# A change to a kernel

A Trainium2 kernel in Tile for eight cores. Each change is traced through the code before it is run; then its result is given, and at the end why.

## The inputs

From the reference program:

~~~python
D_MODEL = 1024
BATCH = 1
SEQ = 256
DEPTH = 1
RNN_WIDTH = 512
RNN_BLOCKS = 8
RNN_BLOCK = RNN_WIDTH // RNN_BLOCKS
RNN_CONV = 4
RG_C = 8.0
NSA_HEADS = 8
NSA_KV_HEADS = 2
HEAD_DIM = 64
NSA_GROUP = NSA_HEADS // NSA_KV_HEADS
NSA_WIDTH = NSA_HEADS * HEAD_DIM
KV_WIDTH = NSA_KV_HEADS * HEAD_DIM
N_NSA_BRANCHES = 3
CMP_LEN = 32
CMP_STRIDE = 16
CMP_HIDDEN = 128
SEL_LEN = 64
SEL_TOPK = 16
WINDOW = 512
Q_BLOCK = 128
SC_WIDTH = 512
SC_CONV = 3
N_MIXERS = 3
N_GROUPS = 4
EXPERTS_PER_GROUP = 8
N_EXPERTS = N_GROUPS * EXPERTS_PER_GROUP
EXPERT_HIDDEN = 256
TOPK_IN_GROUP = 2
IN_SPLITS = (RNN_WIDTH, RNN_WIDTH, NSA_WIDTH) + (KV_WIDTH,) * 6 + (NSA_HEADS * N_NSA_BRANCHES,) + (SC_WIDTH,) * 3 + (N_MIXERS * D_MODEL,)
IN_WIDTH = sum(IN_SPLITS)
RMS_EPS = 1e-6
NEG_INF = -1e30
FORCE_SCORE = 1e6
kernel_name = 'hybrid_rglru_nsa_shortconv_hmoe'
~~~

The reference program's inputs, by name, type and shape, before any split over the cores:

~~~text
x: bfloat16 [1, 256, 1024]
mix_norm: bfloat16 [1, 1024]
w_in: bfloat16 [1, 1024, 6936]
rnn_conv_w: bfloat16 [1, 4, 512]
rnn_conv_b: bfloat16 [1, 512]
rg_wa: bfloat16 [1, 8, 64, 64]
rg_ba: bfloat16 [1, 8, 64]
rg_wx: bfloat16 [1, 8, 64, 64]
rg_bx: bfloat16 [1, 8, 64]
rg_lambda: bfloat16 [1, 512]
cmp_pe: bfloat16 [1, 2, 32, 64]
cmp_w1: bfloat16 [1, 2, 2048, 128]
cmp_b1: bfloat16 [1, 2, 128]
cmp_w2: bfloat16 [1, 2, 128, 64]
cmp_b2: bfloat16 [1, 2, 64]
q_norm: bfloat16 [1, 64]
k_norm: bfloat16 [1, 3, 64]
sc_conv_w: bfloat16 [1, 3, 512]
w_rnn_out: bfloat16 [1, 512, 1024]
w_nsa_out: bfloat16 [1, 512, 1024]
w_sc_out: bfloat16 [1, 512, 1024]
w_out: bfloat16 [1, 1024, 1024]
ffn_norm: bfloat16 [1, 1024]
router_group_w: bfloat16 [1, 1024, 4]
router_group_b: bfloat16 [1, 4]
router_expert_w: bfloat16 [1, 1024, 32]
router_expert_b: bfloat16 [1, 32]
exp_w_gate: bfloat16 [1, 32, 1024, 256]
exp_w_up: bfloat16 [1, 32, 1024, 256]
exp_w_down: bfloat16 [1, 32, 256, 1024]
~~~

## The kernel

This version passes the check below.

~~~python
from concourse import mybir, bass
from concourse.masks import make_identity
F = mybir.dt.float32
B = mybir.dt.bfloat16
ACT = mybir.ActivationFunctionType
ALU = mybir.AluOpType
AX = mybir.AxisListType
SH = ("core_a", "core_b", "hbm")
GROUP = [list(range(8))]
EPS = 1e-6
def input_shard_spec():
    return {
        "rnn_conv_w": (None, None, SH), "rnn_conv_b": (None, SH),
        "rg_wa": (None, SH, None, None), "rg_ba": (None, SH, None),
        "rg_wx": (None, SH, None, None), "rg_bx": (None, SH, None),
        "rg_lambda": (None, SH), "sc_conv_w": (None, None, SH),
        "w_rnn_out": (None, None, SH), "w_nsa_out": (None, None, SH),
        "w_sc_out": (None, None, SH), "w_out": (None, None, SH),
        "cmp_w1": (None, None, SH, None), "ffn_norm": (None, SH), "router_group_w": (None, SH, None),
        "router_expert_w": (None, SH, None),
        "exp_w_gate": (None, SH, None, None), "exp_w_up": (None, SH, None, None),
        "exp_w_down": (None, SH, None, None),
    }
def kernel(tc, ins, outs):
    nc = tc.nc
    V, S, G, T = nc.vector, nc.scalar, nc.gpsimd, nc.tensor
    out = outs[0]
    w_in = ins["w_in"][0]
    pid = nc.sync.partition_id()
    grp = pid // 4
    sync = mybir.DependencyInfo(mybir.DependencyClass.Sync, mybir.DependencyReason.DATA)
    def after(ins_, *others):
        for o in others:
            tc.add_manual_dep(ins_.ins, o.ins.name, sync, reason="queue depth")
    with tc.sbuf_pool(name="sb", bufs=1) as sb, tc.psum_pool(name="ps", bufs=8) as pp:
        ET = mybir.EngineType
        order = tc.manual_schedule(engines={ET.Activation, ET.SP, ET.PE, ET.DVE})
        order.__enter__()
        def tile(shape, dt, name):
            return sb.tile(shape, dt, name=name)
        def ps(name, dt=F):
            return pp.tile([128, 512 if dt == F else 1024], dt, name=name, tag="bank", uniquify=True)
        LNEXP, TANH, SQRT = "natural_log_exp_and_others", "exp_and_others", "sqrt_and_others"
        I32 = mybir.dt.int32
        DEPTH = 3.6
        chain = []
        def load(out_, in_, *deps, depth=DEPTH):
            d = nc.sync.dma_start(out=out_, in_=in_)
            esz = 1
            for n_ in out_.shape:
                esz *= n_
            run = out_.shape[-1] * 2
            cost = max(0.06, esz * 2 / (330e3 if run >= 512 else 180e3))
            tot = cost
            for prev, pcst in reversed(chain):
                tot += pcst
                if tot > depth:
                    after(d, prev)
                    break
            after(d, *deps)
            chain.append((d, cost))
            return d
        x_t = tile([128, 2, 1024], B, "x_t")
        for a in range(2):
            load(x_t[:, a], ins["x"][0, 128 * a:128 * a + 128])
        idb = tile([128, 128], B, "idb")
        with tc.high_priority():
            make_identity(nc, idb[:])
        oneb = tile([128, 128], B, "oneb")
        V.memset(oneb[:], 1.0)
        junkb = tile([128, 512], B, "junkb")
        V.memset(junkb[:], 0.0)
        onef = tile([128, 128], F, "onef")
        V.memset(onef[:], 1.0)
        blk = tile([128, 128], F, "blk")
        V.memset(blk[:], 0.0)
        V.memset(blk[0:64, 0:64], 1.0)
        V.memset(blk[64:128, 64:128], 1.0)
        mneg = tile([128, 128], B, "mneg")
        V.memset(mneg[:], 0.0)
        ups = tile([128, 128], B, "ups")
        V.memset(ups[:], 1.0)
        mc = tile([128, 2, 15], F, "mc")
        V.memset(mc[:], 0.0)
        anym = tile([128, 2], F, "anym")
        V.memset(anym[:], 1.0)
        epst = tile([128, 1], F, "epst")
        V.memset(epst[:], EPS)
        kc2 = tile([128, 2, 304], B, "kc2")
        V.memset(kc2[:, :, 288:304], 0.0)
        ci = tile([128, 259], B, "ci")
        V.memset(ci[:, 0:3], 0.0)
        pidv = nc.vector.partition_id()
        G.affine_select(out=mneg[:], in_=mneg[:], compare_op=ALU.is_ge, fill=-1e30, base=0, pattern=[[-1, 128]], channel_multiplier=1)
        G.affine_select(out=mc[:], in_=mc[:], compare_op=ALU.is_ge, fill=-1e30, base=-31, pattern=[[128, 2], [-16, 15]], channel_multiplier=1)
        G.affine_select(out=anym[:], in_=anym[:], compare_op=ALU.is_ge, fill=0.0, base=-31, pattern=[[128, 2]], channel_multiplier=1)
        G.affine_select(out=ups[:], in_=ups[:], compare_op=ALU.is_gt, fill=0.0, base=0, pattern=[[1, 128]], channel_multiplier=-1)
        PE2 = tile([64, 2, 64], B, "PE2")
        PR = tile([16, 128], B, "PR")
        V.memset(PR[:], 0.0)
        gcol = tile([128, 8], B, "gcol")
        S.dma_start(out=gcol[:], in_=ins["mix_norm"][0].rearrange("(p k) -> p k", p=128))
        S.dma_start(out=PE2[:], in_=ins["cmp_pe"][0].rearrange("a l d -> (a l) d").unsqueeze(1).to_broadcast([64, 2, 64]))
        S.preload_act_table_set(LNEXP)
        S.dma_start(out=PR[8:9, :].rearrange("r (b d) -> r b d", b=2), in_=ins["q_norm"][:, :].unsqueeze(1).to_broadcast([1, 2, 64]))
        S.dma_start(out=PR[9:10, :], in_=ins["k_norm"][0, 1:3].rearrange("(o a) d -> o (a d)", o=1))
        G.dma_start(out=PR[0:4, 0:64], in_=ins["rnn_conv_w"][0])
        G.dma_start(out=PR[1:4, 64:128], in_=ins["sc_conv_w"][0])
        G.dma_start(out=PR[4:5, 0:64], in_=ins["rnn_conv_b"][:, :])
        G.dma_start(out=PR[5:6, 0:64], in_=ins["rg_ba"][0])
        G.dma_start(out=PR[6:7, 0:64], in_=ins["rg_bx"][0])
        G.dma_start(out=PR[7:8, 0:64], in_=ins["rg_lambda"][:, :])
        G.dma_start(out=PR[10:11, 0:64], in_=ins["k_norm"][0, 0:1])
        G.dma_start(out=PR[11:13, 0:64], in_=ins["cmp_b2"][0])
        G.dma_start(out=PR[13:15, :], in_=ins["cmp_b1"][0])
        wab = tile([64, 2, 64], B, "wab")
        G.dma_start(out=wab[:, 0], in_=ins["rg_wa"][0, 0])
        G.dma_start(out=wab[:, 1], in_=ins["rg_wx"][0, 0])
        ioti = tile([128, 256], I32, "ioti")
        G.iota(ioti[:], pattern=[[1, 256]], base=1, channel_multiplier=0)
        wk = w_in.rearrange("(p k) c -> p k c", p=128)
        def load_cols(t, specs):
            for dst, off, n in specs:
                load(t[:, :, dst:dst + n], wk[:, :, off:off + n] if isinstance(off, int) else wk[:, :, bass.ds(off, n)])
        w_cv = tile([128, 8, 256], B, "w_cv")
        load_cols(w_cv, [(0, 1536, 256)])
        cw1 = tile([128, 2, 4, 128], B, "cw1")
        load(cw1[0:64], ins["cmp_w1"][0].rearrange("a (l d) f -> d a l f", d=64))
        w_qk = tile([128, 8, 192], B, "w_qk")
        load_cols(w_qk, [(0, pid * 64 + 1024, 64), (64, grp * 64 + 1792, 64), (128, grp * 64 + 2048, 64)])
        w_rs = tile([128, 8, 320], B, "w_rs")
        load_cols(w_rs, [(0, pid * 64, 64), (64, pid * 64 + 2840, 64), (128, pid * 64 + 512, 64), (192, pid * 64 + 3352, 64)])
        w_v = tile([128, 8, 131], B, "w_v")
        load_cols(w_v, [(0, grp * 64 + 1920, 64), (64, grp * 64 + 2176, 64), (128, pid * 3 + 2304, 3)])
        cw2 = tile([128, 2, 64], B, "cw2")
        b2r = tile([1, 64], B, "b2r")
        load_cols(w_rs, [(256, pid * 64 + 2328, 64)])
        w_mg = tile([128, 8, 384], B, "w_mg")
        load_cols(w_mg, [(128 * j, pid * 128 + 3864 + 1024 * j, 128) for j in range(3)])
        wo = tile([128, 8, 128], B, "wo")
        won = tile([64, 8, 128], B, "won")
        load(wo[0:64], ins["w_rnn_out"][0].rearrange("(p r) c -> p r c", p=64))
        load(wo[64:128], ins["w_sc_out"][0].rearrange("(p r) c -> p r c", p=64))
        load(won[:], ins["w_nsa_out"][0].rearrange("(p r) c -> p r c", p=64))
        wout = tile([128, 8, 128], B, "wout")
        load(wout[:], ins["w_out"][0].rearrange("(p r) c -> p r c", p=128))
        fg = tile([128, 1], B, "fg")
        fgb = tile([128, 128], B, "fgb")
        wr = tile([128, 36], B, "wr")
        rb = tile([128, 36], B, "rb")
        wg = [tile([128, 8, 256], B, f"wg{e}") for e in range(4)]
        wu = [tile([128, 8, 256], B, f"wu{e}") for e in range(4)]
        wd = [tile([128, 2, 1024], B, f"wd{e}") for e in range(4)]
        ew = []
        for e in range(4):
            for t, nme in ((wg, "exp_w_gate"), (wu, "exp_w_up")):
                src = ins[nme][0, e].rearrange("(k p) c -> p k c", p=128)
                for h in range(4):
                    ew.append((t[e][:, 2 * h:2 * h + 2], src[:, 2 * h:2 * h + 2]))
        for c in range(2):
            for e in range(4):
                src = ins["exp_w_down"][0, e].rearrange("(k p) c -> p k c", p=128)
                for f in range(2):
                    ew.append((wd[e][:, f:f + 1, 512 * c:512 * c + 512], src[:, f:f + 1, 512 * c:512 * c + 512]))
        def load_experts(n, *deps):
            for i in range(min(n, len(ew))):
                load(*ew.pop(0), *(deps if i == 0 else ()), depth=3.2)
        load_experts(12)
        idf = tile([128, 128], F, "idf")
        V.tensor_copy(idf[:], idb[:])
        gcf = tile([128, 8], F, "gcf")
        V.tensor_copy(gcf[:], gcol[:])
        def warm(n):
            w = ps("warm")
            for _ in range(n):
                T.matmul(w[:], lhsT=oneb[:], rhs=junkb[:], start=True, stop=True)
        warm(5)
        ss = tile([128, 2], F, "ss")
        junk = tile([128, 1024], B, "junk")
        junk2 = tile([128, 1024], B, "junk2")
        V.scalar_tensor_tensor(junk2[:], x_t[:, 0], 1.0, x_t[:, 0], ALU.mult, ALU.mult, accum_out=ss[:, 0:1])
        S.activation(junk[:], x_t[:, 1], ACT.Square, accum_out=ss[:, 1:2])
        xk = x_t[:].rearrange("p a (d k) -> p a k d", k=8)
        xps = [ps(f"xp{k}", B) for k in range(4)]
        for a in range(2):
            for k in range(8):
                c = (k % 2) * 256 + 128 * a
                T.transpose(xps[k // 2][:, c:c + 128], xk[:, a, k], idb[:])
        prpe = ps("prpe", B)
        T.transpose(prpe[:, 0:64], PE2[:].rearrange("r b d -> r (b d)"), idb[0:64, 0:64])
        warm(1)
        rst = tile([128, 2], F, "rst")
        S.activation(rst[:], ss[:], ACT.Ln, scale=1.0 / 1024, bias=epst[:])
        S.activation(rst[:], rst[:], ACT.Exp, scale=-0.5)
        xhi = [tile([128, 256], B, f"xhi{k}") for k in range(8)]
        xlo = [tile([128, 256], B, f"xlo{k}") for k in range(8)]
        def hi(k):
            c = (k % 2) * 256
            if k in (2, 3, 6, 7):
                V.tensor_scalar(xhi[k][:], xps[k // 2][:, c:c + 256], gcf[:, k:k + 1], None, ALU.mult)
            else:
                S.activation(xhi[k][:], xps[k // 2][:, c:c + 256], ACT.Copy, scale=gcf[:, k:k + 1])
        def lo(k):
            c = (k % 2) * 256
            V.scalar_tensor_tensor(xlo[k][:], xps[k // 2][:, c:c + 256], gcf[:, k:k + 1], xhi[k][:], ALU.mult, ALU.subtract)
        hi(3)
        V.tensor_copy(kc2[:, :, 256:288], prpe[:, 0:64].rearrange("p (a l) -> p a l", a=2))
        dg = tile([128, 2, 128], F, "dg")
        rbp = ps("rbp")
        for a in range(2):
            V.tensor_scalar(dg[:, a], idf[:], rst[:, a:a + 1], None, ALU.mult)
            T.matmul(rbp[:, 128 * a:128 * a + 128], lhsT=onef[:], rhs=dg[:, a], start=True, stop=True)
        for k in (0, 1, 2, 4, 5, 7, 6):
            hi(k)
        S.copy(cw1[64:128], cw1[0:64])
        KO = (3, 0, 2, 1, 4, 7, 5, 6)
        rbc = tile([128, 256], F, "rbc")
        V.tensor_copy(rbc[:], rbp[:, 0:256])
        eu = tile([128, 2], F, "eu")
        G.tensor_scalar(eu[:], ss[:], 64 * EPS / 1024, 64 * EPS * EPS, ALU.mult, ALU.add)
        dge = tile([128, 2, 128], B, "dge")
        for a in range(2):
            G.tensor_scalar(dge[:, a], idb[:], eu[:, a:a + 1], None, ALU.mult)
        def proj(p, cols, rhs=xhi, start=True, stop=True, rows=slice(0, 128)):
            for k in KO:
                T.matmul(p[rows, 0:256], lhsT=cols(k), rhs=rhs[k][:], start=start and k == KO[0], stop=stop and k == KO[7])
        pcs = [ps("pc0"), ps("pc1")]
        for j in range(2):
            proj(pcs[j], lambda k: w_cv[:, k, 128 * j:128 * j + 128])
        lo(3)
        V.tensor_tensor(kc2[:, 0, 0:256], pcs[0][:, 0:256], rbc[:], ALU.mult)
        lo(0)
        V.tensor_tensor(kc2[:, 1, 0:256], pcs[1][:, 0:256], rbc[:], ALU.mult)
        kcs = tile([128, 2, 4, 17], B, "kcs")
        for j in range(2):
            V.tensor_copy(kcs[:, j], kc2[:, j, bass.ds(pidv * 4, 272)].rearrange("p (c l) -> p l c", l=16)[:, 0:4, :])
        cpay = tile([128, 2, 2, 17], F, "cpay")
        pcg = [ps("pcg0"), ps("pcg1")]
        for j in range(2):
            for l in range(4):
                for g in range(2):
                    T.matmul(pcg[g][:, 17 * j:17 * j + 17], lhsT=cw1[64 * g:64 * g + 64, j, l], rhs=kcs[64 * g:64 * g + 64, j, l], start=l == 0, stop=l == 3)
        V.tensor_copy(cpay[:, 0].rearrange("p a b -> p (a b)"), pcg[0][:, 0:34])
        S.copy(cpay[:, 1].rearrange("p a b -> p (a b)"), pcg[1][:, 0:34])
        ca = tile([128, 8, 68], F, "ca")
        with tc.collective(replica_groups=GROUP, shared_outs=[ca[:]], sems=1) as cc:
            i0 = cc.remote_dma_broadcast_einops(ca[:], cpay[:].rearrange("p g a b -> p (g a b)"), remote_sem=cc.sems[0], repeat="R p f -> S p R f")
            cc.wait_inc(cc.sems[0], i0, acquire=[ca[:]])
        G.dma_start(out=cw2[:], in_=ins["cmp_w2"][0].rearrange("a f d -> f a d"))
        G.dma_start(out=b2r[:], in_=ins["cmp_b2"][0, 1:2])
        G.dma_start(out=fg[:], in_=ins["ffn_norm"][0].rearrange("(p k) -> p k", p=128))
        G.dma_start(out=fgb[:], in_=ins["ffn_norm"][0].partition_broadcast(128))
        G.dma_start(out=wr[:, 0:4], in_=ins["router_group_w"][0])
        G.dma_start(out=wr[:, 4:36], in_=ins["router_expert_w"][0])
        G.dma_start(out=rb[:, 0:4], in_=ins["router_group_b"][0].partition_broadcast(128))
        G.dma_start(out=rb[:, 4:36], in_=ins["router_expert_b"][0].partition_broadcast(128))
        lo(2)
        wqq = tile([128, 8, 2, 64], B, "wqq")
        V.tensor_copy(wqq[:], w_qk[:, :, 0:64].unsqueeze(2).to_broadcast([128, 8, 2, 64]))
        pq, pk_ = ps("pq"), ps("pk_")
        cq = lambda k: wqq[:, k].rearrange("p a b -> p (a b)")
        ck = lambda k: w_qk[:, k, 64:192]
        proj(pk_, ck, stop=False)
        prp = ps("prp", B)
        T.transpose(prp[:, 0:15], PR[0:15, :], idb[0:15, 0:15])
        PT = tile([128, 15], F, "PT")
        def pc(i, lo=0, hi=128):
            return PT[lo:hi, i:i + 1]
        for k in (1, 4, 7, 5, 6):
            lo(k)
        V.tensor_copy(PT[:], prp[:, 0:15])
        dtap = tile([128, 4, 128], B, "dtap")
        for i in range(4):
            G.tensor_scalar(dtap[:, i], idb[:], pc(i), None, ALU.mult)
        proj(pq, cq, stop=False)
        proj(pk_, ck, rhs=xlo, start=False)
        proj(pq, cq, rhs=xlo, start=False)
        p5 = ps("p5")
        sqq = tile([128, 256], F, "sqq")
        sqk = tile([128, 256], F, "sqk")
        rsq = tile([128, 256], F, "rsq")
        rsk = tile([128, 256], F, "rsk")
        qn = tile([128, 256], F, "qn")
        kn = tile([128, 256], F, "kn")
        ssp = [ps("ssq"), ps("ssk")]
        def sumsq(sp, sq):
            T.matmul(sp[:, 0:256], lhsT=blk[:], rhs=sq[:], start=True, stop=False, skip_group_check=True)
            for a in range(2):
                T.matmul(sp[:, 128 * a:128 * a + 128], lhsT=oneb[:], rhs=dge[:, a], start=False, stop=a == 1, skip_group_check=True)
        S.activation(sqk[:], pk_[:, 0:256], ACT.Square)
        S.activation(sqq[:], pq[:, 0:256], ACT.Square)
        sumsq(ssp[1], sqk)
        sumsq(ssp[0], sqq)
        proj(p5, lambda k: w_rs[:, k, 0:128])
        hid = tile([128, 2, 16], B, "hid")
        zz = tile([128, 34], F, "zz")
        bt = tile([128, 2], F, "bt")
        z = tile([128, 2, 15], F, "z")
        z2 = tile([128, 2, 15], F, "z2")
        zv = zz[:].rearrange("p (a c) -> p a c", a=2)
        V.tensor_reduce(zz[:], ca[:, :, bass.ds(pidv // 4 * 34, 34)].rearrange("p r c -> p c r"), axis=AX.X, op=ALU.add)
        lam = tile([64, 4], F, "lam")
        hb = tile([64, 2], F, "hb")
        nrst = tile([128, 2], F, "nrst")
        V.tensor_scalar(lam[:, 0:1], pc(7, 0, 64), -1.0, None, ALU.mult)
        V.tensor_tensor(bt[:], zv[:, :, 16], PT[:, 13:15], ALU.add)
        V.tensor_tensor(lam[:, 1:2], lam[:, 0:1], pc(7, 0, 64), ALU.min)
        V.tensor_tensor(z[:], zv[:, :, 0:15], bt[:].unsqueeze(2).to_broadcast([128, 2, 15]), ALU.add)
        V.tensor_scalar(hb[:], PT[0:64, 5:7], 0.5, None, ALU.mult)
        V.tensor_tensor(z2[:], z[:], z[:], ALU.mult)
        V.tensor_scalar(nrst[:], rst[:], -1.0, None, ALU.mult)
        V.tensor_scalar(z2[:], z2[:], 0.044715, 1.0, ALU.mult, ALU.add)
        V.tensor_tensor(z2[:], z2[:], z[:], ALU.mult)
        S.activation(z2[:], z2[:], ACT.Exp, scale=-2 * 0.7978845608028654)
        S.activation(rsk[:], ssp[1][:, 0:256], ACT.Ln, scale=1.0 / 64)
        S.activation(rsk[:], rsk[:], ACT.Exp, scale=-0.5)
        S.activation(rsq[:], ssp[0][:, 0:256], ACT.Ln, scale=1.0 / 64)
        S.activation(rsq[:], rsq[:], ACT.Exp, scale=-0.5)
        S.activation(lam[:, 1:2], lam[:, 1:2], ACT.Exp)
        S.activation(lam[:, 1:2], lam[:, 1:2], ACT.Ln, bias=1.0)
        V.tensor_scalar(z2[:], z2[:], 1.0, None, ALU.add)
        V.reciprocal(z2[:], z2[:])
        V.tensor_tensor(hid[:, :, 0:15], z2[:], z[:], ALU.mult)
        pk = ps("pk")
        T.matmul(pk[0:64, 0:15], lhsT=cw2[:, 0], rhs=hid[:, 0, 0:15], start=True, stop=True)
        T.matmul(pk[0:15, 64:128], lhsT=hid[:, 1, 0:15], rhs=cw2[:, 1], start=True, stop=False)
        T.matmul(pk[0:15, 64:128], lhsT=oneb[0:1, 0:15], rhs=b2r[:], start=False, stop=True)
        kcp = tile([64, 15], F, "kcp")
        ksq = tile([64, 15], F, "ksq")
        kcn = tile([64, 15], F, "kcn")
        vc = tile([15, 64], B, "vc")
        V.scalar_tensor_tensor(kn[:], pk_[:, 0:256], pc(9), rsk[:], ALU.mult, ALU.mult)
        V.scalar_tensor_tensor(qn[:], pq[:, 0:256], pc(8), rsq[:], ALU.mult, ALU.mult)
        V.tensor_scalar(kcp[:], pk[0:64, 0:15], pc(11, 0, 64), None, ALU.add)
        V.tensor_tensor(ksq[:], kcp[:], kcp[:], ALU.mult)
        V.tensor_scalar(kcn[:], kcp[:], pc(10, 0, 64), None, ALU.mult)
        V.tensor_copy(vc[:], pk[0:15, 64:128])
        V.tensor_tensor(ci[0:64, 3:259], p5[0:64, 0:256], rbc[0:64, :], ALU.mult)
        xown = tile([128, 2, 128], B, "xown")
        V.tensor_copy(xown[:], x_t[:, :, bass.ds(pidv * 128, 128)])
        V.scalar_tensor_tensor(lam[:, 2:3], lam[:, 0:1], 0.0, lam[:, 1:2], ALU.max, ALU.add)
        V.tensor_scalar(lam[:, 2:3], lam[:, 2:3], 4.0, None, ALU.mult)
        V.tensor_scalar(lam[:, 3:4], lam[:, 2:3], -1.0, None, ALU.mult)
        mx = tile([128, 2, 3], F, "mx")
        nm = tile([128, 2, 3], F, "nm")
        sm = tile([128, 2, 3], F, "sm")
        fac = tile([128, 2, 3], F, "fac")
        ge = tile([128, 2, 3], F, "ge")
        krs = tile([128, 15], F, "krs")
        sc, P = {}, {}
        sps = {1: ps("s1"), 2: ps("s2")}
        pk2 = ps("pk2")
        for a in range(2):
            for j, r in ((1, 0), (2, 64)):
                o = sps[j][:, 128 * a:128 * a + 128 * (a + 1)]
                T.matmul(o, lhsT=qn[r:r + 64, 128 * a:128 * a + 128], rhs=kn[r:r + 64, 0:128 * (a + 1)], start=True, stop=False)
                sc[j, a] = o
            for j in (1, 2):
                T.matmul(sps[j][:, 256 * a:256 * a + 128], lhsT=idb[:], rhs=mneg[:], start=False, stop=True)
            if a == 0:
                T.matmul(pk2[:, 0:15], lhsT=onef[0:64, :], rhs=ksq[:], start=True, stop=True)
                S.activation(krs[:], pk2[:, 0:15], ACT.Ln, scale=1.0 / 64, bias=epst[:])
                S.activation(krs[:], krs[:], ACT.Exp, scale=-0.5)
                S.preload_act_table_set(TANH)
        for a in range(2):
            T.matmul(pk2[:, 16 + 16 * a:16 * a + 31], lhsT=qn[0:64, 128 * a:128 * a + 128], rhs=kcn[:], start=True, stop=True)
        s0 = pk2[:, 16:48]
        pcv, p6 = ps("pcv"), ps("p6")
        for i in range(4):
            T.matmul(pcv[0:64, 0:256], lhsT=dtap[0:64, i, 0:64], rhs=ci[0:64, i:i + 256], start=i == 0, stop=i == 3)
        ub = tile([64, 256], B, "ub")
        pv = ps("pv")
        for a in range(2):
            for k in KO:
                T.matmul(pv[:, 256 * a:256 * a + 131], lhsT=xhi[k][:, 128 * a:128 * a + 128], rhs=w_v[:, k], start=k == KO[0], stop=k == KO[7])
        proj(p6, lambda k: w_rs[:, k, 128:256])
        pri = ps("pri")
        def rowmax(j):
            for a in range(2):
                V.reduce_max(mx[:, a, j:j + 1], sc[j, a], axis=AX.X)
            V.tensor_scalar(nm[:, :, j:j + 1], mx[:, :, j:j + 1], -0.125, None, ALU.mult)
        def expo(j):
            for a in range(2):
                n = 15 if j == 0 else 128 * (a + 1)
                P[j, a] = tile([128, n], B, f"P{j}{a}")
                S.activation(P[j, a][:], sc[j, a], ACT.Exp, scale=0.125, bias=nm[:, a, j:j + 1], accum_out=sm[:, a, j:j + 1])
        def gate(j):
            V.scalar_tensor_tensor(fac[:, :, j], ge[:, :, j], 1.0, sm[:, :, j], ALU.add, ALU.mult)
            V.reciprocal(fac[:, :, j], fac[:, :, j])
            if j == 0:
                V.tensor_tensor(fac[:, :, 0], fac[:, :, 0], anym[:], ALU.mult)
            for a in range(2):
                V.tensor_scalar(P[j, a][:], P[j, a][:], fac[:, a, j:j + 1], None, ALU.mult)
        vt = tile([128, 2, 128], B, "vt")
        rowmax(1)
        expo(1)
        scm = tile([128, 2, 15], F, "scm")
        rowmax(2)
        V.tensor_scalar(ub[:], pcv[0:64, 0:256], pc(4, 0, 64), None, ALU.add)
        for j in range(2):
            T.matmul(pri[0:64, 256 * j:256 * j + 256], lhsT=wab[:, j], rhs=ub[:], start=True, stop=True)
        expo(2)
        V.tensor_tensor(scm[:], s0.rearrange("p (a c) -> p a c", a=2)[:, :, 0:15], krs[:].unsqueeze(1).to_broadcast([128, 2, 15]), ALU.mult)
        V.tensor_tensor(scm[:], scm[:], mc[:], ALU.add)
        V.reduce_max(mx[:, :, 0], scm[:], axis=AX.X)
        V.tensor_scalar(nm[:, :, 0:1], mx[:, :, 0:1], -0.125, None, ALU.mult)
        for a in range(2):
            sc[0, a] = scm[:, a]
        for a in range(2):
            S.activation(ge[:, a], pv[:, 256 * a + 128:256 * a + 131], ACT.Exp, scale=nrst[:, a:a + 1])
        expo(0)
        for a in range(2):
            S.activation(vt[:, a], pv[:, 256 * a:256 * a + 128], ACT.Copy, scale=rst[:, a:a + 1])
        rysh = tile([128, 256], F, "rysh")
        shb = tile([128, 2, 256], F, "shb")
        gate(1)
        V.tensor_tensor(rysh[:], p6[:, 0:256], rbc[:], ALU.mult)
        gl = tile([64, 256], F, "gl")
        S.activation(gl[:], rysh[0:64, :], ACT.Square, scale=0.044715 ** 0.5)
        G.tensor_tensor(shb[64:128, 0], rysh[64:128, :], rbc[64:128, :], ALU.mult)
        Tr = tile([64, 2, 256], F, "Tr")
        for j in range(2):
            S.activation(Tr[:, j], pri[0:64, 256 * j:256 * j + 256], ACT.Tanh, scale=0.5, bias=hb[:, j:j + 1])
        aa_ = tile([64, 256], F, "aa_")
        S.activation(aa_[:], Tr[:, 0], ACT.Exp, scale=lam[:, 3:4], bias=lam[:, 3:4])
        st = tile([64, 256], F, "st")
        S.activation(st[:], Tr[:, 0], ACT.Tanh, scale=lam[:, 2:3], bias=lam[:, 2:3])
        ry = rysh[0:64, :]
        iu = tile([64, 256], F, "iu")
        G.tensor_scalar(iu[:], Tr[:, 1], 1.0, None, ALU.add)
        G.tensor_tensor(iu[:], iu[:], ub[:], ALU.mult)
        PTs = tile([128, 6, 128], B, "PTs")
        blocks = [(j, a, kb) for j in (1, 2) for a in range(2) for kb in range(a + 1)]
        ptps = {}
        def ptr(j):
            ptp = ptps[j] = ps(f"ptp{j}", B)
            for i, (jj, a, kb) in enumerate(blocks):
                if jj == j:
                    T.transpose(ptp[:, 128 * (i % 3):128 * (i % 3) + 128], P[j, a][:, 128 * kb:128 * kb + 128], idb[:])
            return lambda: V.tensor_copy(PTs[:, 3 * (j - 1):3 * j].rearrange("p a b -> p (a b)"), ptp[:, 0:384])
        m2 = tile([64, 256], F, "m2")
        pm = []
        def merge_gate(j):
            pm.append(ps(f"pm{j}"))
            proj(pm[j], lambda k: w_mg[:, k, 128 * j:128 * j + 128])
        c1 = ptr(1)
        p7 = ps("p7")
        proj(p7, lambda k: w_rs[:, k, 256:320], rows=slice(64, 128))
        gate(2)
        V.scalar_tensor_tensor(gl[:], gl[:], 1.0, ry, ALU.add, ALU.mult)
        S.activation(gl[:], gl[:], ACT.Tanh, scale=0.7978845608028654)
        S.preload_act_table_set(SQRT)
        c2 = ptr(2)
        gate(0)
        PTc = tile([15, 256], B, "PTc")
        for a in range(2):
            T.transpose(ptps[2][0:15, 384 + 128 * a:512 + 128 * a], P[0, a][:], idb[:])
        merge_gate(0)
        c1()
        V.tensor_tensor(m2[:], aa_[:], aa_[:], ALU.mult)
        c2()
        V.scalar_tensor_tensor(m2[:], m2[:], 1.0, st[:], ALU.add, ALU.mult)
        V.tensor_copy(PTc[:], ptps[2][0:15, 384:640])
        V.tensor_tensor(ci[64:128, 3:259], p5[64:128, 0:256], shb[64:128, 0], ALU.mult)
        S.activation(m2[:], m2[:], ACT.Sqrt, scale=0.25)
        yp = ps("yp")
        for a in range(2):
            o = yp[0:64, 128 * a:128 * a + 128]
            mine = [(i, j, kb) for i, (j, aa, kb) in enumerate(blocks) if aa == a]
            for n, (i, j, kb) in enumerate(mine):
                T.matmul(o, lhsT=vt[:, kb, 64 * (j - 1):64 * j], rhs=PTs[:, i], start=n == 0, stop=False)
            T.matmul(o, lhsT=vc[:], rhs=PTc[:, 128 * a:128 * a + 128], start=False, stop=True)
        pcw = ps("pcw")
        for i in range(4):
            T.matmul(pcw[64:128, 0:256], lhsT=dtap[64:128, i, 64:128], rhs=ci[64:128, i:i + 256], start=i == 0, stop=i == 3)
        tg = [tile([128, 256], F, f"tg{j}") for j in range(3)]
        V.tensor_tensor(tg[0][:], pm[0][:, 0:256], rbc[:], ALU.mult)
        V.tensor_tensor(iu[:], iu[:], m2[:], ALU.mult)
        YN = tile([64, 256], B, "YN")
        S.copy(YN[:], yp[0:64, 0:256])
        S.preload_act_table_set(TANH)
        hh = tile([64, 256], F, "hh")
        V.tensor_tensor_scan(hh[:], aa_[:], iu[:], 0.0, ALU.mult, ALU.add)
        G.tensor_scalar(gl[:], gl[:], 1.0, None, ALU.add)
        G.tensor_tensor(gl[:], gl[:], ry, ALU.mult)
        V.tensor_tensor(shb[64:128, 1], pcw[64:128, 0:256], rbc[64:128, :], ALU.mult)
        RN = tile([64, 256], B, "RN")
        SC = tile([128, 256], B, "SC")
        V.scalar_tensor_tensor(RN[:], hh[:], 0.5, gl[:], ALU.mult, ALU.mult)
        m1 = V.tensor_tensor(SC[64:128, :], p7[64:128, 0:256], shb[64:128, 1], ALU.mult)
        load_experts(9, m1)
        for j in (1, 2):
            merge_gate(j)
        for j in (0, 1, 2):
            if j:
                V.tensor_tensor(tg[j][:], pm[j][:, 0:256], rbc[:], ALU.mult)
            S.activation(tg[j][:], tg[j][:], ACT.Tanh, scale=0.5)
        S.preload_act_table_set(LNEXP)
        RNa = tile([64, 8, 256], B, "RNa")
        SCa = tile([128, 8, 256], B, "SCa")
        YNa = tile([64, 8, 256], B, "YNa")
        spread = "R (p k) f -> S (R p) k f"
        with tc.collective(replica_groups=GROUP, shared_outs=[RNa[:], SCa[64:128], YNa[:]], sems=3) as cc:
            i0 = cc.remote_dma_broadcast_einops(YNa[:], YN[:], remote_sem=cc.sems[0], repeat=spread, sizes=dict(k=8))
            i1 = cc.remote_dma_broadcast_einops(RNa[:], RN[:], remote_sem=cc.sems[1], repeat=spread, sizes=dict(k=8))
            i2 = cc.remote_dma_broadcast_einops(SCa[64:128], SC[64:128, :], remote_sem=cc.sems[2], repeat=spread, sizes=dict(k=8))
            cc.wait_inc(cc.sems[0], i0, acquire=[YNa[:]])
            cc.wait_inc(cc.sems[1], i1, acquire=[RNa[:]])
            cc.wait_inc(cc.sems[2], i2, acquire=[SCa[64:128]])
        acc = tile([128, 256], F, "acc")
        tmp = [tile([128, 256], F, f"tmp{j}") for j in range(2)]
        mg = tile([128, 256], B, "mg")
        pj = [ps("pj0"), ps("pj1"), ps("pj2")]
        for j, (w, src) in enumerate(((won, YNa[:]), (wo[0:64], RNa[:]), (wo[64:128], SCa[64:128]))):
            for r in range(8):
                T.matmul(pj[j][:, 0:256], lhsT=w[:, r], rhs=src[:, r], start=r == 0, stop=r == 7)
        V.scalar_tensor_tensor(tmp[0][:], tg[1][:], 1.0, pj[0][:, 0:256], ALU.add, ALU.mult)
        V.scalar_tensor_tensor(tmp[1][:], tg[0][:], 1.0, pj[1][:, 0:256], ALU.add, ALU.mult)
        V.scalar_tensor_tensor(acc[:], tg[2][:], 1.0, pj[2][:, 0:256], ALU.add, ALU.mult)
        V.tensor_tensor(tmp[0][:], tmp[0][:], tmp[1][:], ALU.add)
        m1 = V.tensor_tensor(mg[:], acc[:], tmp[0][:], ALU.add)
        load_experts(9, m1)
        pxo = ps("pxo", B)
        for a in range(2):
            T.transpose(pxo[:, 128 * a:128 * a + 128], xown[:, a], idb[:])
        xoT = tile([128, 256], F, "xoT")
        V.tensor_copy(xoT[:], pxo[:, 0:256])
        fgf = tile([128, 1], F, "fgf")
        V.tensor_copy(fgf[:], fg[:])
        wrf = tile([128, 36], F, "wrf")
        V.tensor_scalar(wrf[:], wr[:], fgf[:], None, ALU.mult)
        rbf = tile([128, 36], F, "rbf")
        V.tensor_copy(rbf[:], rb[:])
        iot = tile([128, 256], F, "iot")
        V.tensor_copy(iot[:], ioti[:])
        warm(11)
        Ma = tile([128, 8, 256], B, "Ma")
        with tc.collective(replica_groups=GROUP, shared_outs=[Ma[:]], sems=1) as cc:
            i0 = cc.remote_dma_broadcast_einops(Ma[:], mg[:], remote_sem=cc.sems[0], repeat=spread, sizes=dict(k=8))
            cc.wait_inc(cc.sems[0], i0, acquire=[Ma[:]])
        x2 = tile([128, 2, 128], F, "x2")
        xg = tile([128, 2, 128], B, "xg")
        s37 = tile([128, 2, 37], F, "s37")
        pxT = ps("pxT")
        for r in range(8):
            T.matmul(pxT[:, 0:256], lhsT=wout[:, r], rhs=Ma[:, r], start=r == 0, stop=r == 7)
        x2T = tile([128, 256], F, "x2T")
        V.scalar_tensor_tensor(x2T[:], pxT[:, 0:256], 0.5, xoT[:], ALU.mult, ALU.add)
        sqT = tile([128, 256], B, "sqT")
        S.activation(sqT[:], x2T[:], ACT.Square)
        px = ps("px")
        plg = ps("plg")
        def xtok(a):
            for r in range(8):
                T.matmul(px[:, 128 * a:128 * a + 128], lhsT=Ma[:, r, 128 * a:128 * a + 128], rhs=wout[:, r], start=r == 0, stop=r == 7)
        xtok(0)
        for a in range(2):
            T.matmul(plg[:, 64 * a:64 * a + 36], lhsT=x2T[:, 128 * a:128 * a + 128], rhs=wrf[:], start=True, stop=True)
            T.matmul(plg[:, 64 * a + 36:64 * a + 37], lhsT=sqT[:, 128 * a:128 * a + 128], rhs=oneb[:, 0:1], start=True, stop=True)
        xtok(1)
        m1 = V.tensor_copy(s37[:], plg[:, 0:128].rearrange("p (a c) -> p a c", a=2)[:, :, 0:37])
        load_experts(1, m1)
        V.scalar_tensor_tensor(x2[:].rearrange("p a c -> p (a c)"), px[:, 0:256], 0.5, xown[:].rearrange("p a c -> p (a c)"), ALU.mult, ALU.add)
        m1 = V.tensor_tensor(xg[:], x2[:], fgb[:].unsqueeze(1).to_broadcast([128, 2, 128]), ALU.mult)
        warm(13)
        load_experts(48, m1)
        xa = tile([128, 8, 256], B, "xa")
        la = tile([128, 8, 74], F, "la")
        with tc.collective(replica_groups=GROUP, shared_outs=[xa[:], la[:]], sems=2) as cc:
            i1 = cc.remote_dma_broadcast_einops(la[:], s37[:].rearrange("p a c -> p (a c)"), remote_sem=cc.sems[1], repeat="R p f -> S p R f")
            i0 = cc.remote_dma_broadcast_einops(xa[:], xg[:].rearrange("p a c -> p (a c)"), remote_sem=cc.sems[0], repeat="R p f -> S p R f")
            cc.wait_inc(cc.sems[1], i1, acquire=[la[:]])
            cc.wait_inc(cc.sems[0], i0, acquire=[xa[:]])
        xav = xa[:].rearrange("p r (a c) -> p r a c", a=2)
        lg = tile([128, 2, 36], F, "lg")
        lav = la[:].rearrange("p r (a c) -> p a c r", a=2)
        sq2 = tile([128, 2], F, "sq2")
        V.tensor_reduce(sq2[:], lav[:, :, 36], axis=AX.X, op=ALU.add)
        V.tensor_reduce(lg[:], lav[:, :, 0:36], axis=AX.X, op=ALU.add)
        rs2 = tile([128, 2], F, "rs2")
        S.activation(rs2[:], sq2[:], ACT.Ln, scale=1.0 / 1024, bias=epst[:])
        S.activation(rs2[:], rs2[:], ACT.Exp, scale=-0.5)
        S.preload_act_table_set(TANH)
        for a in range(2):
            V.scalar_tensor_tensor(lg[:, a, 0:36], lg[:, a, 0:36], rs2[:, a:a + 1], rbf[:], ALU.mult, ALU.add)
        gmx = tile([128, 2], F, "gmx")
        gv = pidv // 2
        t8 = tile([128, 2, 8], F, "t8")
        for a in range(2):
            V.max(t8[:, a], lg[:, a, bass.ds(gv * 8 + 4, 8)])
        V.reduce_max(gmx[:], lg[:, :, 0:4], axis=AX.X)
        own = lg[:, :, bass.ds(pidv * 4 + 4, 4)]
        msk = tile([128, 2, 1], F, "msk")
        mk = tile([128, 2, 4], F, "mk")
        V.tensor_tensor(mk[:], own, t8[:, :, 1:2].to_broadcast([128, 2, 4]), ALU.is_ge)
        V.tensor_tensor(msk[:], lg[:, :, bass.ds(gv, 1)], gmx[:].unsqueeze(2), ALU.is_ge)
        mkb = tile([128, 2, 4], B, "mkb")
        ex = tile([128, 2, 5], F, "ex")
        V.tensor_tensor(ex[:, :, 0:4], own, t8[:, :, 0:1].to_broadcast([128, 2, 4]), ALU.subtract)
        V.tensor_tensor(mkb[:], mk[:], msk[:].to_broadcast([128, 2, 4]), ALU.mult)
        pps = ps("pps")
        pcn = ps("pcn")
        T.matmul(pps[:, 0:8], lhsT=ups[:], rhs=mkb[:].rearrange("p a e -> p (a e)"), start=True, stop=False, skip_group_check=True)
        T.matmul(pps[:, 4:8], lhsT=oneb[:], rhs=mkb[:, 0], start=False, stop=True, skip_group_check=True)
        T.matmul(pcn[:, 0:4], lhsT=oneb[:], rhs=mkb[:, 0], start=True, stop=False)
        T.matmul(pcn[:, 0:4], lhsT=oneb[:], rhs=mkb[:, 1], start=False, stop=True)
        warm(2)
        xn = [tile([128, 8, 128], B, f"xn{a}") for a in range(2)]
        S.activation(xn[1][:], xav[:, :, 1], ACT.Copy, scale=rs2[:, 1:2])
        gx = tile([128, 2, 4], F, "gx")
        V.tensor_scalar(xn[0][:], xav[:, :, 0], rs2[:, 0:1], None, ALU.mult)
        posm = tile([128, 8], F, "posm")
        V.scalar_tensor_tensor(posm[:], pps[:, 0:8], 1.0, mkb[:].rearrange("p a e -> p (a e)"), ALU.add, ALU.mult)
        cmax = tile([128, 1], F, "cmax")
        V.reduce_max(cmax[:], pcn[:, 0:4], axis=AX.X)
        cnti = tile([128, 1], mybir.dt.int32, "cnti")
        def make_sel(h, sel):
            V.tensor_tensor(sel[:].rearrange("p a e s -> p (a e) s"), iot[:, 32 * h:32 * h + 32].unsqueeze(1).to_broadcast([128, 8, 32]),
                            posm[:].unsqueeze(2).to_broadcast([128, 8, 32]), ALU.is_equal)
        sel0 = tile([128, 2, 4, 32], B, "sel0")
        make_sel(0, sel0)
        V.tensor_copy(cnti[:], cmax[:])
        V.tensor_tensor(ex[:, :, 4:5], t8[:, :, 1:2], t8[:, :, 0:1], ALU.subtract)
        V.tensor_scalar(ex[:], ex[:], 0.0, None, ALU.min)
        V.tensor_tensor(gx[:], lg[:, :, 0:4], gmx[:].unsqueeze(2).to_broadcast([128, 2, 4]), ALU.subtract)
        S.activation(ex[:], ex[:], ACT.Exp)
        S.activation(gx[:], gx[:], ACT.Exp)
        wt = tile([128, 8], F, "wt")
        gt = [tile([128, 8, 128], B, f"gt{a}") for a in range(2)]
        def moe_bufs(n):
            return dict(xs=[tile([128, 2, 128], B, f"xs{n}{i}") for i in range(4)], selw=tile([128, 2, 128], B, f"selw{n}"),
                        selT=tile([128, 2, 128], B, f"selT{n}"), ys=[tile([128, 256], B, f"ys{n}{c}") for c in range(4)],
                        sl=[tile([128, 64], F, f"sl{n}{e}") for e in range(4)],
                        hd=[tile([128, 2, 32], B, f"hd{n}{e}") for e in range(4)])
        def moe_pass(h, sel, bufs):
            xs, selw, selT, ys = bufs["xs"], bufs["selw"], bufs["selT"], bufs["ys"]
            for kk in range(4):
                p = ps(f"pg{h}{kk}")
                for k in range(2):
                    for a in range(2):
                        T.matmul(p[:, 128 * k:128 * k + 128], lhsT=xn[a][:, 2 * kk + k], rhs=sel[:, a].rearrange("p e s -> p (e s)"), start=a == 0, stop=a == 1)
                (V.tensor_copy if kk % 2 else S.copy)(xs[kk][:].rearrange("p a b -> p (a b)"), p[:, 0:256])
            if h == 0:
                gsum = tile([128, 2], F, "gsum")
                V.reduce_sum(gsum[:], gx[:], axis=AX.X)
                den = tile([128, 2], F, "den")
                V.scalar_tensor_tensor(den[:], ex[:, :, 4], 1.0, gsum[:], ALU.add, ALU.mult)
                V.reciprocal(den[:], den[:])
                V.scalar_tensor_tensor(wt[:].rearrange("p (a e) -> p a e", a=2), ex[:, :, 0:4], 0.5, den[:].unsqueeze(2).to_broadcast([128, 2, 4]), ALU.mult, ALU.mult)
            V.tensor_tensor(selw[:].rearrange("p a (e s) -> p (a e) s", e=4), sel[:].rearrange("p a e s -> p (a e) s"), wt[:].unsqueeze(2).to_broadcast([128, 8, 32]), ALU.mult)
            pd = [ps(f"pd{h}{c}") for c in range(4)]
            pgu = [ps(f"pgu{h}{i}") for i in range(4)]
            def up(e):
                sl, hd = bufs["sl"][e], bufs["hd"][e]
                for i, w in enumerate((wg, wu)):
                    p = pgu[2 * (e % 2) + i]
                    for f in range(2):
                        for k in range(8):
                            T.matmul(p[:, 32 * f:32 * f + 32], lhsT=w[e][:, k, 128 * f:128 * f + 128], rhs=xs[k // 2][:, k % 2, 32 * e:32 * e + 32], start=k == 0, stop=k == 7)
                    if i == 0:
                        S.activation(sl[:], p[:, 0:64], ACT.Tanh, scale=0.5)
                        V.scalar_tensor_tensor(sl[:], sl[:], 1.0, p[:, 0:64], ALU.add, ALU.mult)
                V.tensor_tensor(hd[:].rearrange("p a b -> p (a b)"), sl[:], p[:, 0:64], ALU.mult)
            def down(es, c):
                for f in range(2):
                    for e in es:
                        T.matmul(pd[c][32 * e:32 * e + 32, 0:256], lhsT=bufs["hd"][e][:, f], rhs=wd[e][:, f, 256 * c:256 * c + 256], start=f == 0, stop=f == 1, tile_position=(0, 32 * e))
            for e in range(4):
                up(e)
            p = ps(f"pst{h}", B)
            for a in range(2):
                T.transpose(p[:, 128 * a:128 * a + 128], selw[:, a], idb[:])
            V.tensor_copy(selT[:].rearrange("p a b -> p (a b)"), p[:, 0:256])
            down((0, 1, 2), 0)
            down((0, 1, 2), 1)
            for c in range(4):
                down((3,), c)
                if c < 2:
                    down((0, 1, 2), c + 2)
                (S.copy if c % 2 else V.tensor_copy)(ys[c][:], pd[c][:, 0:256])
            for a in range(2):
                for c in range(4):
                    p = ps(f"psc{h}{a}{c}")
                    o = gt[a][:, 2 * c:2 * c + 2].rearrange("p s f -> p (s f)")
                    T.matmul(p[:, 0:256], lhsT=selT[:, a], rhs=ys[c][:], start=True, stop=True)
                    if h > 0:
                        V.tensor_tensor(o, p[:, 0:256], o, ALU.add)
                    else:
                        (S.copy if c % 2 else V.tensor_copy)(o, p[:, 0:256])
        moe_pass(0, sel0, moe_bufs("a"))
        order.__exit__(None, None, None)
        cnt = nc.values_load(cnti[0:1, 0:1], engines=(mybir.EngineType.PE, mybir.EngineType.Activation, mybir.EngineType.DVE), min_val=0, max_val=256)
        selx = tile([128, 2, 4, 32], B, "selx")
        bufx = moe_bufs("x")
        with tc.If(cnt > 32, preferred_fallthrough_block=False):
            make_sel(1, selx)
            moe_pass(1, selx, bufx)
            with tc.If(cnt > 64):
                for h in range(2, 8):
                    make_sel(h, selx)
                    moe_pass(h, selx, bufx)
        order = tc.manual_schedule(engines={ET.Activation, ET.SP, ET.PE, ET.DVE})
        order.__enter__()
        yr = [tile([128, 8, 128], B, f"yr{a}") for a in range(2)]
        y4 = [tile([128, 4, 128], B, f"y4{a}") for a in range(2)]
        y2 = [tile([128, 2, 128], B, f"y2{a}") for a in range(2)]
        ysum = [tile([128, 128], B, f"ysum{a}") for a in range(2)]
        yo = [tile([128, 128], B, f"yo{a}") for a in range(2)]
        ya = [tile([128, 8, 128], B, f"ya{a}") for a in range(2)]
        with tc.collective(replica_groups=GROUP, shared_outs=[yr[0][:], yr[1][:], ya[0][:], ya[1][:]], sems=4) as cc:
            inc = [cc.remote_dma_broadcast_einops(yr[a][:], gt[a][:], remote_sem=cc.sems[a], rearrange="R p S f -> S p R f") for a in range(2)]
            for a in range(2):
                cc.wait_inc(cc.sems[a], inc[a], acquire=[yr[a][:]])
                pr = yr[a][:].rearrange("p (g two) f -> p g two f", two=2)
                V.tensor_tensor(y4[a][:], pr[:, :, 0], pr[:, :, 1], ALU.add)
                V.tensor_tensor(y2[a][:], y4[a][:, 0:2], y4[a][:, 2:4], ALU.add)
                V.tensor_tensor(ysum[a][:], y2[a][:, 0], y2[a][:, 1], ALU.add)
                V.tensor_tensor(yo[a][:], ysum[a][:], x2[:, a], ALU.add)
            inc = [cc.remote_dma_broadcast_einops(ya[a][:], yo[a][:], remote_sem=cc.sems[2 + a], repeat="R p f -> S p R f") for a in range(2)]
            for a in range(2):
                cc.wait_inc(cc.sems[2 + a], inc[a], acquire=[ya[a][:]])
        order.__exit__(None, None, None)
        for a in range(2):
            nc.sync.dma_start(out=out[0, 128 * a:128 * a + 128], in_=ya[a][:].rearrange("p r f -> p (r f)"))
~~~

## The check

Each version is built for the chip and then run in the instruction-level simulator with its race detector on. The run must end, and the outputs must be finite and agree with the reference within bounds. A version can fail by a data race, a semaphore race, a deadlock, NaN or inf, wrong values, a read of memory that it has not written, or a refusal by the build. The simulator fills memory that was never written with NaN and refuses most reads of bytes that still belong to an earlier tile. Tile gives a tile its slot at its first write; tiles of one tag take their slots in the order in which the code first writes them, while other ready work may be reordered; a deadlock over slots is found when the kernel is built.

## Change 1, to the kernel above

~~~diff
--- before.py
+++ after.py
@@ -613,13 +613,12 @@
         V.scalar_tensor_tensor(posm[:], pps[:, 0:8], 1.0, mkb[:].rearrange("p a e -> p (a e)"), ALU.add, ALU.mult)
         cmax = tile([128, 1], F, "cmax")
         V.reduce_max(cmax[:], pcn[:, 0:4], axis=AX.X)
-        cnti = tile([128, 1], mybir.dt.int32, "cnti")
+        cnti = tile([128, 1], I32, "cnti")
         def make_sel(h, sel):
             V.tensor_tensor(sel[:].rearrange("p a e s -> p (a e) s"), iot[:, 32 * h:32 * h + 32].unsqueeze(1).to_broadcast([128, 8, 32]),
                             posm[:].unsqueeze(2).to_broadcast([128, 8, 32]), ALU.is_equal)
         sel0 = tile([128, 2, 4, 32], B, "sel0")
         make_sel(0, sel0)
-        V.tensor_copy(cnti[:], cmax[:])
         V.tensor_tensor(ex[:, :, 4:5], t8[:, :, 1:2], t8[:, :, 0:1], ALU.subtract)
         V.tensor_scalar(ex[:], ex[:], 0.0, None, ALU.min)
         V.tensor_tensor(gx[:], lg[:, :, 0:4], gmx[:].unsqueeze(2).to_broadcast([128, 2, 4]), ALU.subtract)
@@ -629,7 +628,7 @@
         gt = [tile([128, 8, 128], B, f"gt{a}") for a in range(2)]
         def moe_bufs(n):
             return dict(xs=[tile([128, 2, 128], B, f"xs{n}{i}") for i in range(4)], selw=tile([128, 2, 128], B, f"selw{n}"),
-                        selT=tile([128, 2, 128], B, f"selT{n}"), ys=[tile([128, 256], B, f"ys{n}{c}") for c in range(4)],
+                        selT=tile([128, 264], B, f"selT{n}"), ys=tile([128, 8, 128], B, f"ys{n}"),
                         sl=[tile([128, 64], F, f"sl{n}{e}") for e in range(4)],
                         hd=[tile([128, 2, 32], B, f"hd{n}{e}") for e in range(4)])
         def moe_pass(h, sel, bufs):
@@ -670,28 +669,62 @@
             p = ps(f"pst{h}", B)
             for a in range(2):
                 T.transpose(p[:, 128 * a:128 * a + 128], selw[:, a], idb[:])
-            V.tensor_copy(selT[:].rearrange("p a b -> p (a b)"), p[:, 0:256])
+            V.tensor_copy(selT[:, 0:256], p[:, 0:256])
             down((0, 1, 2), 0)
             down((0, 1, 2), 1)
             for c in range(4):
                 down((3,), c)
                 if c < 2:
                     down((0, 1, 2), c + 2)
-                (S.copy if c % 2 else V.tensor_copy)(ys[c][:], pd[c][:, 0:256])
+                (S.copy if c % 2 else V.tensor_copy)(ys[:, 2 * c:2 * c + 2].rearrange("p s f -> p (s f)"), pd[c][:, 0:256])
+            if h == 0:
+                return
             for a in range(2):
                 for c in range(4):
                     p = ps(f"psc{h}{a}{c}")
                     o = gt[a][:, 2 * c:2 * c + 2].rearrange("p s f -> p (s f)")
-                    T.matmul(p[:, 0:256], lhsT=selT[:, a], rhs=ys[c][:], start=True, stop=True)
-                    if h > 0:
+                    T.matmul(p[:, 0:256], lhsT=selT[:, 128 * a:128 * a + 128], rhs=ys[:, 2 * c:2 * c + 2].rearrange("p s f -> p (s f)"), start=True, stop=True)
+                    if h > 1:
                         V.tensor_tensor(o, p[:, 0:256], o, ALU.add)
                     else:
                         (S.copy if c % 2 else V.tensor_copy)(o, p[:, 0:256])
-        moe_pass(0, sel0, moe_bufs("a"))
+        bufa = moe_bufs("a")
+        V.tensor_copy(bufa["selT"][:, 256:258], cmax[:].to_broadcast([128, 2]))
+        moe_pass(0, sel0, bufa)
+        warm(9)
+        sTa = tile([128, 8, 264], B, "sTa")
+        ysr = tile([128, 8, 128], B, "ysr")
+        yo = [tile([128, 128], B, f"yo{a}") for a in range(2)]
+        yf = [tile([128, 128], F, f"yf{a}") for a in range(2)]
+        ya = [tile([128, 8, 128], B, f"ya{a}") for a in range(2)]
+        with tc.collective(replica_groups=GROUP, shared_outs=[sTa[:, :, 0:258], ysr[:], ya[0][:], ya[1][:]], sems=4) as cc:
+            i0 = cc.remote_dma_broadcast_einops(sTa[:, :, 0:258], bufa["selT"][:, 0:258], remote_sem=cc.sems[0], repeat="R p f -> S p R f")
+            i1 = cc.remote_dma_broadcast_einops(ysr[:], bufa["ys"][:], remote_sem=cc.sems[1], rearrange="R p S f -> S p R f")
+            cc.wait_inc(cc.sems[0], i0, acquire=[sTa[:, :, 0:258]])
+            cc.wait_inc(cc.sems[1], i1, acquire=[ysr[:]])
+            po = [ps("po0"), ps("po1")]
+            for a in range(2):
+                for r in range(8):
+                    T.matmul(po[a][:, 0:128], lhsT=sTa[:, r, 128 * a:128 * a + 128], rhs=ysr[:, r], start=r == 0, stop=r == 7)
+                V.tensor_tensor(yo[a][:], po[a][:, 0:128], x2[:, a], ALU.add)
+            inc = [cc.remote_dma_broadcast_einops(ya[a][:], yo[a][:], remote_sem=cc.sems[2 + a], repeat="R p f -> S p R f") for a in range(2)]
+            for a in range(2):
+                V.tensor_tensor(yf[a][:], po[a][:, 0:128], x2[:, a], ALU.add)
+            call = tile([128, 1], F, "call")
+            V.reduce_max(call[:], sTa[:, :, 256:257].rearrange("p r o -> p (o r)"), axis=AX.X)
+            V.tensor_copy(cnti[:], call[:])
+            for a in range(2):
+                cc.wait_inc(cc.sems[2 + a], inc[a], acquire=[ya[a][:]])
         order.__exit__(None, None, None)
-        cnt = nc.values_load(cnti[0:1, 0:1], engines=(mybir.EngineType.PE, mybir.EngineType.Activation, mybir.EngineType.DVE), min_val=0, max_val=256)
+        for a in range(2):
+            nc.sync.dma_start(out=out[0, 128 * a:128 * a + 128], in_=ya[a][:].rearrange("p r f -> p (r f)"))
+        cnt = nc.values_load(cnti[0:1, 0:1], min_val=0, max_val=256)
         selx = tile([128, 2, 4, 32], B, "selx")
         bufx = moe_bufs("x")
+        yr = [xa[:, :, 128 * a:128 * a + 128] for a in range(2)]
+        y4 = tile([128, 4, 128], F, "y4")
+        yo2 = [tile([128, 128], B, f"yp{a}") for a in range(2)]
+        yb = [Ma[:, :, 128 * a:128 * a + 128] for a in range(2)]
         with tc.If(cnt > 32, preferred_fallthrough_block=False):
             make_sel(1, selx)
             moe_pass(1, selx, bufx)
@@ -699,26 +732,16 @@
                 for h in range(2, 8):
                     make_sel(h, selx)
                     moe_pass(h, selx, bufx)
-        order = tc.manual_schedule(engines={ET.Activation, ET.SP, ET.PE, ET.DVE})
-        order.__enter__()
-        yr = [tile([128, 8, 128], B, f"yr{a}") for a in range(2)]
-        y4 = [tile([128, 4, 128], B, f"y4{a}") for a in range(2)]
-        y2 = [tile([128, 2, 128], B, f"y2{a}") for a in range(2)]
-        ysum = [tile([128, 128], B, f"ysum{a}") for a in range(2)]
-        yo = [tile([128, 128], B, f"yo{a}") for a in range(2)]
-        ya = [tile([128, 8, 128], B, f"ya{a}") for a in range(2)]
-        with tc.collective(replica_groups=GROUP, shared_outs=[yr[0][:], yr[1][:], ya[0][:], ya[1][:]], sems=4) as cc:
-            inc = [cc.remote_dma_broadcast_einops(yr[a][:], gt[a][:], remote_sem=cc.sems[a], rearrange="R p S f -> S p R f") for a in range(2)]
-            for a in range(2):
-                cc.wait_inc(cc.sems[a], inc[a], acquire=[yr[a][:]])
-                pr = yr[a][:].rearrange("p (g two) f -> p g two f", two=2)
-                V.tensor_tensor(y4[a][:], pr[:, :, 0], pr[:, :, 1], ALU.add)
-                V.tensor_tensor(y2[a][:], y4[a][:, 0:2], y4[a][:, 2:4], ALU.add)
-                V.tensor_tensor(ysum[a][:], y2[a][:, 0], y2[a][:, 1], ALU.add)
-                V.tensor_tensor(yo[a][:], ysum[a][:], x2[:, a], ALU.add)
-            inc = [cc.remote_dma_broadcast_einops(ya[a][:], yo[a][:], remote_sem=cc.sems[2 + a], repeat="R p f -> S p R f") for a in range(2)]
-            for a in range(2):
-                cc.wait_inc(cc.sems[2 + a], inc[a], acquire=[ya[a][:]])
-        order.__exit__(None, None, None)
-        for a in range(2):
-            nc.sync.dma_start(out=out[0, 128 * a:128 * a + 128], in_=ya[a][:].rearrange("p r f -> p (r f)"))
+            with tc.collective(replica_groups=GROUP, shared_outs=[xa[:], Ma[:]], sems=4) as cc:
+                inc = [cc.remote_dma_broadcast_einops(yr[a], gt[a][:], remote_sem=cc.sems[a], rearrange="R p S f -> S p R f") for a in range(2)]
+                for a in range(2):
+                    cc.wait_inc(cc.sems[a], inc[a], acquire=[yr[a]])
+                    V.tensor_tensor(y4[:], yr[a][:, 0:4], yr[a][:, 4:8], ALU.add)
+                    V.tensor_tensor(y4[:, 0:2], y4[:, 0:2], y4[:, 2:4], ALU.add)
+                    V.tensor_tensor(y4[:, 0], y4[:, 0], y4[:, 1], ALU.add)
+                    V.tensor_tensor(yo2[a][:], y4[:, 0], yf[a][:], ALU.add)
+                inc = [cc.remote_dma_broadcast_einops(yb[a], yo2[a][:], remote_sem=cc.sems[2 + a], repeat="R p f -> S p R f") for a in range(2)]
+                for a in range(2):
+                    cc.wait_inc(cc.sems[2 + a], inc[a], acquire=[yb[a]])
+            for a in range(2):
+                nc.sync.dma_start(out=out[0, 128 * a:128 * a + 128].rearrange("p (r f) -> p r f", r=8), in_=yb[a])
~~~

### Trace

1. Hunks in order.
- `cnti` gets dtype name `I32`, and its copy from `cmax` goes away.
- `selT` becomes [128, 264] bf16, and the four `ys` tiles become one [128, 8, 128].
- `moe_pass` writes slices of these and returns early for `h == 0`; in the scatter, `h > 0` becomes `h > 1`.
- `cmax` is copied to `selT[:, 256:258]`, then come `warm(9)` and new tiles `sTa, ysr, yo, yf, ya`. A 4-semaphore collective holds 16 matmuls into `po0`/`po1` and a new `call` → `cnti`.
- The output DMAs move before the `If`, and `values_load` loses its engine list.
- The old exchange moves inside the `If`, on `xa` and `Ma`, followed by a second output write.

2. Is the algebra the same? Before, core r formed `selT_r.T @ ys_r` over 1024 columns, sent block S to core S, and core S summed over r. Now `"R p f -> S p R f"` gives every core all of `selT`, and `"R p S f -> S p R f"` gives core S block `ys_r[:, S]`. For r=0, `lhsT=sTa[:, 0, 128a:128a+128]` is [slot 128, token 128] and `rhs=ysr[:, 0]` is [slot 128, 128]. r=3 continues with `start` False, and r=7 stops. `ys[:, 2*c:2*c+2]` holds columns 256c..256c+255, so block S is columns 128S..128S+127: c=0 gives S 0,1 and c=3 gives S 6,7. The sum is the same, kept in fp32 PSUM rather than rounded to bf16 per core. `yo` then adds `x2[:, a]`, which holds the core's own 128 columns.

3. Is every sent byte written? `selT[:, 0:256]` comes from the transpose copy and 256:258 from the `cmax` copy ahead of the pass; only 0:258 is sent. `sTa` columns 258:264 are neither written nor read: matmuls read 0:256 and `reduce_max` reads 256:257. `ys` has all four c slices written, with `pd[c]` rows covered by e=0..3 at 32 rows each. For `bufx`, columns 256 and up are never read. No unwritten byte is touched.

4. Does bf16 spoil the count? Counts lie in 0..256, and every integer up to 256 fits an 8-bit significand. `cmax` is equal on all partitions because `pcn` uses `oneb` over all 128 rows. Thus `call` on partition 0 is the maximum over eight cores, identical everywhere.

5. That equality matters for the collective inside `tc.If(cnt > 32...)`. Every core takes the same branch, so no core waits for a peer that skipped it. The inner `If(cnt > 64)` holds only local work. `values_load` without an engine list has to serve Pool and SP too, since the body now holds remote sends and `nc.sync.dma_start`; the dropped list of three would not have named them.

6. Semaphores in the new collective: `cc.sems[0]`, `[1]`, `[2]` and `[3]` each take exactly one broadcast and one `wait_inc`. PE reads `sTa` and `ysr` after both acquires. The second round depends on `yo`, which depends on `po`; the removed exchange had the same two-round shape, and all its waits went with it. The `If` collective likewise uses sems 0..3 once each. No two of these broadcast calls share a wait.

7. PSUM slots, 8 of one tag, in first-write order: pg0..3, pgu0..3, pst, pd0..pd3, warm, po0, po1. The first pgu write uses the fifth to eighth slots. pst and pd follow as pg copies and pgu reads free slots. At po1 the live tiles are at most four pd, warm and two po. `po` is read by `yo` and later by `yf`, both without any later bank being needed first. There is no cycle. Each `po[a]` has its own bank, so VectorE reading `po[0]` while TensorE writes `po[1]` does not share a bank, as the Trainium skill's PSUM page requires.

8. Operand legality: `V.tensor_tensor(yo, po, x2)` has one PSUM input and one SBUF input. The reduction is a max, so no low-precision accumulation arises. `y4` is fp32, and its in-place adds use identical input and output addresses. The matmuls into `po` are bf16 with 128 output columns.

9. Is there space? Summing with 32-byte padding per partition: through `ioti` 10944; projection and router weights to 40544; experts to 89696; through `dge` 105184; through `kn` 117216; through `hh` 136992; through `YNa` 150304; through `la` 170240; through `gt` 179712; the `a` buffers with `gsum`, `den` 186464. Then `sTa` 4224, `ysr` 2048, `yo` 512, `yf` 1024, `ya` 4096, `call` 32 give 198400. `selx` 512, `bufx` 6688, `y4` 2048 and `yo2` 512 give 208160. The usable size the Trainium skill states under SBUF size, about 208 KiB, is 212992. Some 4.8 KB remain.

10. Reuse of `xa` and `Ma`: could a peer write them while they are still read here? `xa` is last read by the `xn` operations, `Ma` by the `pxT` and `xtok` matmuls. All are local accesses before `sel0` work, and `shared_outs=[xa[:], Ma[:]]` declares the tiles to the collective. Acquires name slices inside them. Whether the builder wants acquires equal to the shared list is not printed; the slices are disjoint for a=0 and a=1.

11. `gt` is first written at h=1 by copies, so h=1 must not add; `h > 1` matches, and h=2..7 add. `wt` was set at h=0 before the return. `yf` keeps residual plus first-pass sum in fp32, so the overflow path adds only `gt`. `make_sel` still reads `posm` and `iot`.

12. `out` is written twice when the branch is taken. Both are sync DMAs, and queue order does not order their writes. The second needs an edge from the first, which Tile must draw on the DRAM rows; its tracking covers write after write, but the treatment of `out` is not printed. The average load is 256*2/32 = 16 per expert, so a count above 32 looks uncommon.

13. Weighing: the certain path is sound in values, bytes, slots and space. The residual doubts are the conditional collective and the double write to `out`. The riskiest new access is the PE read of `sTa`/`ysr`, closed by `cc.wait_inc(cc.sems[1], i1, acquire=[ysr[:]])` and its twin. The forecast is that the version passes.

Verdict before the run: it passes the check (chance of passing: 80 in 100).

### Result

The version passed the check.

## Why change 1 passed

A near version was refused by the build:

~~~text
ValueError: Not enough space for pool "sb" with 212.78125 kb per partition, max_allocated=0 in MemoryType.SB. There was 207.8740234375 kb per partition left
Pool allocated at kernel.py:35
~~~

From that version to this one:

~~~diff
--- before.py
+++ after.py
@@ -722,8 +722,8 @@
         selx = tile([128, 2, 4, 32], B, "selx")
         bufx = moe_bufs("x")
-        yr = [tile([128, 8, 128], B, f"yr{a}") for a in range(2)]
+        yr = [xa[:, :, 128 * a:128 * a + 128] for a in range(2)]
         y4 = tile([128, 4, 128], F, "y4")
         yo2 = [tile([128, 128], B, f"yp{a}") for a in range(2)]
-        yb = [tile([128, 8, 128], B, f"yb{a}") for a in range(2)]
+        yb = [Ma[:, :, 128 * a:128 * a + 128] for a in range(2)]
         with tc.If(cnt > 32, preferred_fallthrough_block=False):
             make_sel(1, selx)
@@ -733,15 +733,15 @@
                     make_sel(h, selx)
                     moe_pass(h, selx, bufx)
-            with tc.collective(replica_groups=GROUP, shared_outs=[yr[0][:], yr[1][:], yb[0][:], yb[1][:]], sems=4) as cc:
-                inc = [cc.remote_dma_broadcast_einops(yr[a][:], gt[a][:], remote_sem=cc.sems[a], rearrange="R p S f -> S p R f") for a in range(2)]
+            with tc.collective(replica_groups=GROUP, shared_outs=[xa[:], Ma[:]], sems=4) as cc:
+                inc = [cc.remote_dma_broadcast_einops(yr[a], gt[a][:], remote_sem=cc.sems[a], rearrange="R p S f -> S p R f") for a in range(2)]
                 for a in range(2):
-                    cc.wait_inc(cc.sems[a], inc[a], acquire=[yr[a][:]])
+                    cc.wait_inc(cc.sems[a], inc[a], acquire=[yr[a]])
                     V.tensor_tensor(y4[:], yr[a][:, 0:4], yr[a][:, 4:8], ALU.add)
                     V.tensor_tensor(y4[:, 0:2], y4[:, 0:2], y4[:, 2:4], ALU.add)
                     V.tensor_tensor(y4[:, 0], y4[:, 0], y4[:, 1], ALU.add)
                     V.tensor_tensor(yo2[a][:], y4[:, 0], yf[a][:], ALU.add)
-                inc = [cc.remote_dma_broadcast_einops(yb[a][:], yo2[a][:], remote_sem=cc.sems[2 + a], repeat="R p f -> S p R f") for a in range(2)]
+                inc = [cc.remote_dma_broadcast_einops(yb[a], yo2[a][:], remote_sem=cc.sems[2 + a], repeat="R p f -> S p R f") for a in range(2)]
                 for a in range(2):
-                    cc.wait_inc(cc.sems[2 + a], inc[a], acquire=[yb[a][:]])
-            for a in range(2):
-                nc.sync.dma_start(out=out[0, 128 * a:128 * a + 128], in_=yb[a][:].rearrange("p r f -> p (r f)"))
+                    cc.wait_inc(cc.sems[2 + a], inc[a], acquire=[yb[a]])
+            for a in range(2):
+                nc.sync.dma_start(out=out[0, 128 * a:128 * a + 128].rearrange("p (r f) -> p r f", r=8), in_=yb[a])
~~~

The tightest place is SBUF space in pool `sb`, where `bufs=1` gives every named tile its own bytes for the whole kernel. The deciding rule comes from the message: the pool's total must fit in the 207.8740234375 kb left, 212863 bytes.

The near version took fresh tiles for the overflow exchange. Two `yr{a}` and two `yb{a}` of `[128, 8, 128]` bf16 cost 4 × 2048 = 8192 bytes per partition, and the build asked for 212.78125 kb (217888 bytes), 5025 too many. This version writes `yr = [xa[:, :, 128 * a:128 * a + 128] for a in range(2)]` and the same for `yb` on `Ma`. That saves exactly 8 kb, leaving 209696 bytes, 3167 under the limit.

The reuse is sound for local data. `Ma` is last read by the `pxT` and `xtok` matmuls and `xa` by the `xn` scalings, all earlier in the code. `shared_outs=[xa[:], Ma[:]]` hands both buffers to the collective, and each `acquire=` makes the later reads of its slice wait for the count. `cnti` is the maximum over all cores' `cmax`, so all eight take the same arm. Whether the test's counts exceed 32, so that the arm runs, is not shown.

On a chip. No chip run of this version is shown, and a pass in the simulator leaves that open.

The trace in hindsight. The forecast was right. Step 9 decided it, by summing the bytes; its final room was overstated but the sign was right.

Step 9 is false in "through `hh` 136992": the tiles give 138528. The 1536 missing bytes carry on, so "208160" should be 209696, which is the near version's 217888 less 8192. "212992" rightly converts the skill's rounded 208 KiB but lies 129 bytes above the message's 212863, and "Some 4.8 KB remain" should be 3167 bytes.

Step 1 is false in calling `yo` and `ya` "new tiles": both stood in the removed block with the same shapes.

The result settles the doubt in step 10 over acquiring slices of shared tiles: the build accepts it. Step 12's second write of `out` rested on unprinted tracking; that the arm ran is not shown.

To carry over. When a change adds a rarely taken exchange to a kernel whose single-buffer pool is nearly full, sum every tile in bytes against what the build leaves, and if dead buffers are reused, find their last readers and check that the collective declares them.
